# A change to a kernel

A Trainium2 kernel in Tile. Each change is traced through the code before it is run; then its result is given, and at the end why.

## The inputs

From the reference program:

~~~python
D_MODEL = 1024
BATCH = 1
SEQ = 128
DEPTH = 2
DEC_BATCH = 1
DEC_SEQ = 1024
PAST_LEN = 128
GRID_W = 64
N_EVEN = (DEPTH + 1) // 2
N_ODD = DEPTH // 2
CONV_CH = D_MODEL // 2
FOURIER_CH = D_MODEL - CONV_CH
FOURIER_GROUPS = 4
FOURIER_GROUP_CH = FOURIER_CH // FOURIER_GROUPS
SSM_GROUP_CH = 16
SSM_GROUPS = D_MODEL // SSM_GROUP_CH
SSM_STATE = 64
D_FF = ((8 * D_MODEL + 3 * 256 - 1) // (3 * 256)) * 256
N_MOD = 6
RMS_EPS = 1e-6
LAMBDA_RE_MAX = -1e-4
kernel_name = 'bidir_conv_fourier_s5_prefix_dit'
_drawn_inputs = setup_inputs
def setup_inputs(seed: int = 0) -> dict:
    key = jax.random.key(seed)
    ks = jax.random.split(key, 24)
    f32 = jnp.float32
    def nrm(k, shape, s):
        return s * jax.random.normal(k, shape, f32)
    G, P, Hg = SSM_GROUPS, SSM_STATE, SSM_GROUP_CH
    lam_shape = (N_ODD, 2, G, P)
    return {
        'x_prompt': nrm(ks[0], (BATCH, SEQ, D_MODEL), 1.0),
        'x_sample': nrm(ks[1], (DEC_BATCH, DEC_SEQ, D_MODEL), 1.0),
        'state_ssm': nrm(ks[2], (DEC_BATCH, N_ODD, 2, G, P, 2), 0.5),
        'c': nrm(ks[3], (DEC_BATCH, D_MODEL), 1.0),
        'c_ctx': nrm(ks[4], (D_MODEL,), 1.0),
        'w_ada': nrm(ks[5], (DEPTH, D_MODEL, N_MOD * D_MODEL), 0.5 * D_MODEL ** -0.5),
        'b_ada': nrm(ks[6], (DEPTH, N_MOD * D_MODEL), 0.02),
        'norm1_g': 1.0 + nrm(ks[7], (DEPTH, D_MODEL), 0.02),
        'norm2_g': 1.0 + nrm(ks[8], (DEPTH, D_MODEL), 0.02),
        'final_g': 1.0 + nrm(ks[9], (D_MODEL,), 0.02),
        'w_in_mix': nrm(ks[10], (N_EVEN, D_MODEL, 3 * CONV_CH + FOURIER_CH), D_MODEL ** -0.5),
        'w_conv': nrm(ks[11], (N_EVEN, 3, CONV_CH), 3 ** -0.5),
        'w_out_mix': nrm(ks[12], (N_EVEN, CONV_CH + FOURIER_CH, D_MODEL), (CONV_CH + FOURIER_CH) ** -0.5),
        'ssm_lambda_re': -0.5 + nrm(ks[13], lam_shape, 0.01),
        'ssm_lambda_im': math.pi * jnp.arange(P, dtype=f32) + nrm(ks[14], lam_shape, 0.01),
        'ssm_log_step': jax.random.uniform(ks[15], (N_ODD, 2, G), f32, math.log(1e-3), math.log(1e-1)),
        'ssm_b_re': nrm(ks[16], (N_ODD, 2, G, P, Hg), (2 * Hg) ** -0.5),
        'ssm_b_im': nrm(ks[17], (N_ODD, 2, G, P, Hg), (2 * Hg) ** -0.5),
        'ssm_c_re': nrm(ks[18], (N_ODD, 2, G, Hg, P), (2 * P) ** -0.5),
        'ssm_c_im': nrm(ks[19], (N_ODD, 2, G, Hg, P), (2 * P) ** -0.5),
        'ssm_d': nrm(ks[20], (N_ODD, D_MODEL), 1.0),
        'w_glu': nrm(ks[21], (N_ODD, D_MODEL, 2 * D_MODEL), D_MODEL ** -0.5),
        'w_ffn_in': nrm(ks[22], (DEPTH, D_MODEL, 2 * D_FF), D_MODEL ** -0.5),
        'w_ffn_out': nrm(ks[23], (DEPTH, D_FF, D_MODEL), D_FF ** -0.5),
    }
def setup_inputs(seed=0):
    import zlib
    import numpy as np
    out = dict(_drawn_inputs(seed))
    spreads = {}
    factors = {'norm1_g': 2.916,
     'norm2_g': 7.542,
     'final_g': 8.098,
     'ssm_lambda_re': 20.704,
     'ssm_c_re': 21.6,
     'state_ssm': 8.0,
     'ssm_c_im': 8.0}
    for name, (base, spread) in spreads.items():
        noise = np.random.default_rng([zlib.crc32(name.encode()), seed]).standard_normal(out[name].shape)
        drawn = base * np.exp(spread * noise) if base else spread * noise
        out[name] = __import__('jax').numpy.asarray(drawn.astype(out[name].dtype))
    for name, factor in factors.items():
        out[name] = (out[name] * factor).astype(out[name].dtype)
    return out
~~~

## The kernel

This version passes the check below. Parts that the changes do not touch are left out, as marked.

~~~python
import math
from contextlib import ExitStack
import numpy as np
import concourse.bass as bass
import concourse.tile as tile
from concourse import mybir
from concourse.masks import make_identity
from concourse._compat import with_exitstack
F32 = mybir.dt.float32
F32R = mybir.dt.float32r
I32 = mybir.dt.int32
AF = mybir.ActivationFunctionType
OP = mybir.AluOpType
PSUM = bass.MemoryType.PSUM
DRAM = bass.MemoryType.DRAM
D = 1024
NF = D // 128
LAT = 1024
CTX = 128
TOK = LAT + CTX
CW = 384
NCH = TOK // CW
DFF = 2816
NH = DFF // 128
GRID = 64
EPS = 1e-6
T8 = 8
NC_LAT = LAT // T8
NC_CTX = CTX // T8
UW = NC_CTX + 1 + NC_LAT
W = UW + 1
LX = NC_CTX + 1
SLOT = 8 * W
def segs(ch):
    lo, hi = ch * CW, (ch + 1) * CW
    out = []
    if lo < LAT:
        out.append((lo, min(hi, LAT), 0))
    if hi > LAT:
        out.append((max(lo, LAT), hi, 1))
    return out
@with_exitstack
# ... lines 43 to 49 left out
):
    nc = tc.nc
    V, S, G, PE = nc.vector, nc.scalar, nc.gpsimd, nc.tensor
    uid = [0]
    def nm(p):
        uid[0] += 1
        return f"{p}{uid[0]}"
    const = ctx.enter_context(tc.tile_pool(name="const", bufs=1))
    dram = ctx.enter_context(tc.tile_pool(name="dram", bufs=1, space=DRAM))
    psp = ctx.enter_context(tc.tile_pool(name="psp", bufs=1, space=PSUM))
    wp = ctx.enter_context(tc.tile_pool(name="wp", bufs=2))
    xp = ctx.enter_context(tc.tile_pool(name="xp", bufs=8))
    sqp = ctx.enter_context(tc.tile_pool(name="sqp", bufs=3))
    rqp = ctx.enter_context(tc.tile_pool(name="rqp", bufs=16))
    def bank(p="mm"):
        return psp.tile([128, 512], F32, tag="mm", name=nm(p), bufs=6)
    def aux(p="ax"):
        return psp.tile([128, 512], F32, tag="ax", name=nm(p), bufs=2)
    def xtile(p="x"):
        return xp.tile([128, TOK], F32, tag="x", name=nm(p))
    ident = const.tile([128, 128], F32, name="ident")
    make_identity(nc, ident)
    ones = const.tile([128, 1], F32, name="ones")
    V.memset(ones, 1.0)
    vec_a = const.tile([128, 96], F32, name="vec_a")
    vec_b = const.tile([128, 64], F32, name="vec_b")
    modt = [const.tile([128, 48, 2], F32, name=f"modt{l}") for l in range(2)]
    scale_t = [const.tile([128, 4, 8, 2], F32, name=f"scalet{l}") for l in range(2)]
    cond = const.tile([128, 8, 32], F32, name="cond")
    sel = const.tile([128, 2], F32, name="sel")
    N1, N2, FG, WC = 0, 16, 32, 40
    NVB = 52
    def load_w(src, k0, nk, c0, ncol):
        raw = wp.tile([128, 1024], F32, tag="wraw", name=nm("wraw"))
        r3 = raw[:, :nk * ncol].rearrange("p (k c) -> p k c", k=nk)
        nc.sync.dma_start(r3, src[k0 * 128:(k0 + nk) * 128, c0:c0 + ncol].rearrange("(k p) c -> p k c", p=128))
        hi = wp.tile([128, 1024], F32R, tag="whi", name=nm("whi"))
        lo = wp.tile([128, 1024], F32R, tag="wlo", name=nm("wlo"))
        n = nk * ncol
        S.activation(hi[:, :n], raw[:, :n], AF.Copy)
        V.tensor_sub(lo[:, :n], raw[:, :n], hi[:, :n].bitcast(F32))
        return (hi[:, :n].rearrange("p (k c) -> p k c", k=nk), lo[:, :n].rearrange("p (k c) -> p k c", k=nk))
    def mm3(ps, w, wk, wc, xs, start, stop):
        wh = w[0][:, wk, wc:wc + 128]
        wl = w[1][:, wk, wc:wc + 128]
        PE.matmul(ps, wh, xs[0], start=start, stop=False)
        PE.matmul(ps, wh, xs[1], start=False, stop=False)
        PE.matmul(ps, wl, xs[0], start=False, stop=stop)
    def gemm_tile(w, wc, h, ch):
        ps = bank()
        for k in range(NF):
            mm3(ps[:, :CW], w, k, wc, h[k][ch], k == 0, k == NF - 1)
        return ps[:, :CW]
    class Pools:
        def __init__(self, hp, act, tmp, nt=4, na=24, ns=0):
            self.hp, self.act, self.tmp, self.nt, self.na, self.ns = hp, act, tmp, nt, na, ns
        def a(self, p, dt=F32):
            return self.act.tile([128, CW], dt, tag="a", name=nm(p), bufs=self.na)
        def h(self, p, dt=F32):
            return self.hp.tile([128, CW], dt, tag="h", name=nm(p), bufs=48)
        def s(self, p, dt=F32):
            return self.act.tile([128, CW], dt, tag="s", name=nm(p), bufs=self.ns) if self.ns else self.a(p, dt)
        def t(self, p):
            return self.tmp.tile([128, CW], F32, tag="tmp", name=nm(p), bufs=self.nt)
        def pair(self, p, src, lo_eng=None, alloc=None):
            alloc = alloc or self.h
            hi, lo = alloc(p + "h", F32R), alloc(p + "l", F32R)
            S.activation(hi, src, AF.Copy)
            (lo_eng or V).tensor_sub(lo, src, hi.bitcast(F32))
            return hi, lo
    def rsqrt(v, n):
        i1 = rqp.tile([128, 12], I32, tag="rq", name=nm("rq"))
        i2 = rqp.tile([128, 12], I32, tag="rq", name=nm("rq"))
        a = rqp.tile([128, 12], F32, tag="rq", name=nm("rq"))
        V.tensor_scalar(i1[:, :n], v.bitcast(I32), 1, None, op0=OP.arith_shift_right)
        V.tensor_scalar(i2[:, :n], i1[:, :n], -1.0, 1597463007.0, op0=OP.mult, op1=OP.add)
        y = i2[:, :n].bitcast(F32)
        for _ in range(3):
            V.tensor_mul(a[:, :n], y, y)
            V.scalar_tensor_tensor(a[:, :n], a[:, :n], -0.5, v, op0=OP.mult, op1=OP.mult)
            V.scalar_tensor_tensor(y, a[:, :n], 1.5, y, op0=OP.add, op1=OP.mult)
        return y
    class Norm:
        def __init__(self, P):
            self.P, self.r, self.sq = P, {}, {}
            self.ssq = [sqp.tile([128, CW], F32, tag="ssq", name=nm("ssq")) for _ in range(NCH)]
        def add(self, xt, f, ch):
            lo, hi = ch * CW, (ch + 1) * CW
            if f == 0:
                S.activation(self.ssq[ch], xt[:, lo:hi], AF.Square)
                return
            sq = self.P.s("sq")
            S.activation(sq, xt[:, lo:hi], AF.Square)
            if f < NF - 1:
                G.tensor_add(self.ssq[ch], self.ssq[ch], sq)
            else:
                self.sq[ch] = sq
        def finish(self, ch):
            ps = aux("nst")
            sq = self.sq.pop(ch)
            for j in range(3):
                for part in (self.ssq[ch], sq):
                    PE.matmul(ps[:, j:j + 1], part[:, j * 128:(j + 1) * 128], ones, start=part is not sq, stop=part is sq)
            v = rqp.tile([128, 12], F32, tag="rq", name=nm("v"))
            V.tensor_scalar(v[:, :3], ps[:, :3], 1.0 / D, EPS, op0=OP.mult, op1=OP.add)
            self.r[ch] = rsqrt(v[:, :3], 3)
        def scale(self, ch):
            return spread(self.r[ch])
    def spread(r):
        rb = aux("nrb")
        for j in range(3):
            PE.transpose(rb[:, j * 128:(j + 1) * 128], r[:, j:j + 1].to_broadcast([128, 128]), ident)
        return rb
    def modulated(P, rb, ch, xs, l, which, h):
        sc = scale_t[l]
        lo, hi = ch * CW, (ch + 1) * CW
        for f in range(NF):
            t = P.t("t")
            V.tensor_mul(t, xs[f][:, lo:hi], rb[:, :CW])
            for a, b, s in segs(ch):
                S.activation(t[:, a - lo:b - lo], t[:, a - lo:b - lo], AF.Identity,
                             scale=sc[:, which, f, s:s + 1], bias=modt[l][:, 24 * which + f, s:s + 1])
            h[f][ch] = P.pair("h", t, G if f % 2 else V)
    def newh():
        return [[None] * NCH for _ in range(NF)]
    def vectors(P):
        ra = P.t("ra")[:, :128]
        nc.scalar.dma_start(ra[:96], b_ada.rearrange("l (r p) -> (l r) p", p=128))
        pa = aux()
        PE.transpose(pa[:, :96], ra[:96], ident[:96, :96])
        V.tensor_copy(vec_a, pa[:, :96])
        rb = P.t("rb")[:, :128]
        nc.scalar.dma_start(rb[0:8], c.rearrange("o (r p) -> (o r) p", p=128))
        nc.scalar.dma_start(rb[8:16], c_ctx.rearrange("(r p) -> r p", p=128))
        nc.scalar.dma_start(rb[16:32], norm1_g.rearrange("l (r p) -> (l r) p", p=128))
        nc.scalar.dma_start(rb[32:48], norm2_g.rearrange("l (r p) -> (l r) p", p=128))
        nc.scalar.dma_start(rb[48:56], final_g.rearrange("(r p) -> r p", p=128))
        nc.scalar.dma_start(rb[56:68], w_conv.rearrange("o t (r p) -> (o t r) p", p=128))
        pb = aux()
        PE.transpose(pb[:, :68], rb[:68], ident[:68, :68])
        V.tensor_copy(vec_b[:, :NVB], pb[:, 16:68])
        V.memset(cond, 0.0)
        S.activation(cond[:, :, 0:2], pb[:, :16].rearrange("p (s k) -> p k s", s=2), AF.Silu)
        V.memset(sel, 0.0)
        for j in range(4):
            V.tensor_copy(sel[32 * j:32 * j + 2, :], ident[32 * j:32 * j + 2, 32 * j:32 * j + 2])
    def ada_slice(P, l, s, eng=None):
        ps = aux("ada")
        for k in range(8):
            raw = P.s("araw")
            (eng or nc.sync).dma_start(raw, w_ada[l, k * 128:(k + 1) * 128, s * CW:(s + 1) * CW])
            j = k % 4
            PE.matmul(ps[32 * j:32 * j + 32, :CW], cond[:, k, :], raw, start=(k < 4), stop=(k >= 4))
        row = P.t("arow")
        S.activation(row, ps[:, :CW], AF.Copy)
        po = aux("adat")
        for i in range(3):
            PE.matmul(po[:, 2 * i:2 * i + 2], row[:, 128 * i:128 * i + 128], sel, start=True, stop=True)
        V.tensor_add(modt[l][:, 3 * s:3 * s + 3, :], po[:, :6].rearrange("p (i s) -> p i s", s=2),
                     vec_a[:, 48 * l + 3 * s:48 * l + 3 * s + 3, None].to_broadcast([128, 3, 2]))
    def ada_load(pool, l, s):
        raw = pool.tile([128, 8, 128], F32, tag="araw", name=nm("araw"), bufs=1)
        nc.scalar.dma_start(raw, w_ada[l, :, s * 128:s * 128 + 128].rearrange("(k p) c -> p k c", p=128))
        return raw
    def ada_block(P, l, s, raw):
        ps = aux("ada")
        for k in range(8):
            j = k % 4
            PE.matmul(ps[32 * j:32 * j + 32, :128], cond[:, k, :], raw[:, k, :], start=(k < 4), stop=(k >= 4))
        row = P.t("arow")[:, :128]
        S.activation(row, ps[:, :128], AF.Copy)
        po = aux("adat")
        PE.matmul(po[:, 0:2], row, sel, start=True, stop=True)
        V.tensor_scalar(modt[l][:, s, :], po[:, 0:2], vec_a[:, 48 * l + s:48 * l + s + 1], None, op0=OP.add)
    def ada_scale(l, which):
        V.tensor_scalar(scale_t[l][:, which], modt[l][:, 24 * which + 8:24 * which + 16, :], 1.0, None, op0=OP.add)
        g0 = (N1 if which == 0 else N2) + 8 * l
        V.tensor_mul(scale_t[l][:, which], scale_t[l][:, which],
                     vec_b[:, g0:g0 + 8, None].to_broadcast([128, 8, 2]))
    def gate(l, which, f, s):
        return modt[l][:, 24 * which + 16 + f, s:s + 1]
    sgn_col = const.tile([128, 1], F32, name="sgn_col")
    nc.scalar.dma_start(sgn_col, dft_edge)
    def mixer(P, big, x, h, norm2, hn):
        def bslot(p):
            return big.tile([128, TOK], F32, tag="b", name=nm(p))
        small = P.tmp.tile([128, 256], F32, tag="dsm", name="dsm", bufs=1)
        nc.scalar.dma_start(small, dft_small)
        z = []
        zps = P.tmp.tile([128, 512], F32, tag="zps", name="zps", bufs=1)
        zed = P.tmp.tile([128, 4, 2], F32, tag="zed", name="zed", bufs=1)
        s_l = 1.0 / math.sqrt(LAT * 128)
        def four_in(i):
            w = load_w(w_in_mix[0], 0, NF, 1536 + i * 128, 128)
            ft = bslot("f")
            for ch in range(NCH):
                S.activation(ft[:, ch * CW:(ch + 1) * CW], gemm_tile(w, 0, h, ch), AF.Copy)
            fo = bslot("ff")
            V.tensor_add(fo[:, 1:512], ft[:, 1:512], ft[:, 1023:512:-1])
            V.tensor_copy(fo[:, 0:513:512], ft[:, 0:513:512])
            V.memset(fo[:, 513:514], 0.0)
            V.tensor_sub(fo[:, 514:1025], ft[:, 1:512], ft[:, 1023:512:-1])
            return ft, fo
        def channel_dft(i, ft, fo):
            zt = [P.a("z") for _ in range(3)]
            for g in range(3):
                ps = aux("cd")
                for j in range(3):
                    q = 3 * g + j
                    src = ft[:, LAT:TOK] if q == 8 else fo[:, q * 128 + (q >= 4):q * 128 + 128 + (q >= 4)]
                    PE.matmul(ps[:, j * 128:(j + 1) * 128], src, small[:, 128:256] if 4 <= q < 8 else small[:, 0:128],
                              start=True, stop=True)
                S.activation(zt[g], ps[:, :CW], AF.Copy)
            ps = aux("cd")
            PE.matmul(ps[:, :128], ft[:, LAT:TOK], small[:, 128:256], start=True, stop=True)
            PE.matmul(ps[:, 128:129], small[:, :128], fo[:, 512:513], start=True, stop=True)
            S.activation(zps[:, i * 128:(i + 1) * 128], ps[:, :128], AF.Copy, scale=-1.0)
            S.activation(zed[:, i, 0:1], ps[:, 128:129], AF.Copy, scale=s_l)
            S.activation(zed[:, i, 1:2], ps[:, 128:129], AF.Copy, scale=-s_l)
            z.append([zt[q // 3][:, (q % 3) * 128:(q % 3 + 1) * 128] for q in range(9)])
        def conv_part(i):
            wg = load_w(w_in_mix[0], 0, NF, i * 128, 128)
            wv = load_w(w_in_mix[0], 0, NF, 1024 + i * 128, 128)
            qs = []
            for ch in range(NCH):
# ... lines 275 to 279 left out
                for a, b, s in segs(ch):
# ... lines 281 to 285 left out
                    V.scalar_tensor_tensor(qv[:, :, :wd - 1], pv[:, :, 1:], vec_b[:, WC + 8 + i:WC + 9 + i],
                                           qv[:, :, :wd - 1], op0=OP.mult, op1=OP.add)
                qs.append(q)
            wo = load_w(w_in_mix[0], 0, NF, 512 + i * 128, 128)
            for ch in range(NCH):
# ... lines 291 to 301 left out
        for i in range(1, 4):
            ada_slice(P, 0, 8 + 2 * i, nc.scalar)
            cv.append(conv_part(i))
            ada_slice(P, 0, 9 + 2 * i, nc.scalar)
        ada_scale(0, 1)
        dc = [bslot("dc") for _ in range(4)]
        for half in range(2):
            for m, src in enumerate((dft_cos, dft_sin)):
                nc.scalar.dma_start(dc[2 * m + half][:, :1024].rearrange("p (k c) -> p k c", k=2),
                                    src[half * 256:(half + 1) * 256].rearrange("(k p) c -> p k c", p=128))
# ... lines 312 to 334 left out
        for ch in range(NCH):
            for o in range(NF):
                w = load_w(w_out_mix[0], 0, NF, o * 128, 128)
                update(x, o, ch, gemm_tile(w, 0, y, ch), 0, 0)
                norm2.add(x[o], o, ch)
                if ch and o == 0:
                    norm2.finish(ch - 1)
                if ch and o == 1:
                    modulated(P, norm2.scale(ch - 1), ch - 1, x, 0, 1, hn)
        norm2.finish(NCH - 1)
        modulated(P, norm2.scale(NCH - 1), NCH - 1, x, 0, 1, hn)
    def update(x, o, ch, ps, l, which):
        for a, b, s in segs(ch):
            V.scalar_tensor_tensor(x[o][:, a:b], ps[:, a - ch * CW:b - ch * CW], gate(l, which, o, s),
                                   x[o][:, a:b], op0=OP.mult, op1=OP.add)
    def ffn(P, l, x, h, norm_next, steps=None, nsteps=0, at_end=None, per_chunk=None):
        hid = {}
        done = [0.0, 0.0]
        def pump(work):
            done[0] += work
            while steps is not None and done[1] < nsteps * min(1.0, done[0] / (NH * NCH * 2 * 24 + NH * NF * NCH * 3)):
                done[1] += 1
                next(steps, None)
        def inner(j):
            wg = load_w(w_ffn_in[l], 0, NF, j * 128, 128)
            wu = load_w(w_ffn_in[l], 0, NF, DFF + j * 128, 128)
            hid[j] = []
            for ch in range(NCH):
                sg = P.t("sg")
                S.activation(sg, gemm_tile(wg, 0, h, ch), AF.Silu)
                pump(24)
                V.tensor_mul(sg, sg, gemm_tile(wu, 0, h, ch))
                hid[j].append(P.pair("hid", sg, alloc=P.a))
                pump(24)
        def outer(j0, last):
# ... lines 370 to 372 left out
            for o, ch in order:
# ... lines 374 to 377 left out
                if last:
                    norm_next.add(x[o], o, ch)
                    if ch and o == 2:
                        norm_next.finish(ch - 1)
                    if ch and o == 4 and per_chunk:
                        per_chunk(ch - 1)
                    if ch == NCH - 1 and o == NF - 1:
                        norm_next.finish(ch)
                pump(6)
            hid.pop(j0), hid.pop(j0 + 1)
        for j in range(NH):
            inner(j)
            if j >= 2 and j % 2 == 0:
                outer(j - 2, False)
        if steps is not None:
# ... lines 393 to 397 left out
    rho = const.tile([128, 64], F32, name="rho")
    e_d = dram.tile([8, 2, 128, 1024], F32, name="e_d")
    f_d = dram.tile([8, 2, 128, 1024], F32, name="f_d")
    t_d = dram.tile([8, 2, 128, 8 * W], F32, name="t_d")
    m_d = dram.tile([8, 16, T8, 8, 128], F32, name="m_d")
    u_d = dram.tile([8, 128, T8, UW], F32, name="u_d")
    yd_d = dram.tile([8, 128, T8, UW], F32, name="yd_d")
    x_d = dram.tile([8, 128, TOK], F32, name="x_d")
    def exp_poly(P, x, n):
        def t(p, dt=F32):
            return P.s(p, dt)[:, :n]
# ... lines 409 to 412 left out
        V.tensor_scalar(k, k, -12582912.0, None, op0=OP.add)
        yield
        V.scalar_tensor_tensor(r, k, -0.693359375, xc, op0=OP.mult, op1=OP.add)
        V.scalar_tensor_tensor(r, k, 2.12194440e-4, r, op0=OP.mult, op1=OP.add)
        cs = [1.0 / math.factorial(i) for i in range(8)]
        V.tensor_scalar(p, r, cs[7], None, op0=OP.mult)
        for i in range(6, 0, -1):
            V.scalar_tensor_tensor(p, p, cs[i], r, op0=OP.add, op1=OP.mult)
            if i % 3 == 1:
                yield
        V.tensor_scalar(k, k, 127.0, 8388608.0, op0=OP.add, op1=OP.mult)
        V.tensor_copy(ki, k)
        V.scalar_tensor_tensor(p, p, 1.0, ki.bitcast(F32), op0=OP.add, op1=OP.mult)
        return p
    def sincos(P, a, n):
        def t(p):
            return P.s(p)[:, :n]
# ... lines 430 to 433 left out
        for bits in (8, 8, 8):
            e = math.floor(math.log2(rest))
            q = 2.0 ** (e - bits + 1)
            parts.append(math.floor(rest / q) * q)
            rest -= parts[-1]
        parts.append(rest)
        V.tensor_scalar(k, a, 1.0 / two_pi, 12582912.0, op0=OP.mult, op1=OP.add)
        V.tensor_scalar(k, k, -12582912.0, None, op0=OP.add)
        V.scalar_tensor_tensor(r, k, -parts[0], a, op0=OP.mult, op1=OP.add)
        yield
        for q in parts[1:]:
            V.scalar_tensor_tensor(r, k, -q, r, op0=OP.mult, op1=OP.add)
        yield
        V.tensor_mul(z, r, r)
        c_s = [(-1.0) ** i / math.factorial(2 * i + 1) for i in range(9)]
        c_c = [(-1.0) ** i / math.factorial(2 * i) for i in range(10)]
        V.tensor_scalar(sn, z, c_s[8], None, op0=OP.mult)
        for i in range(7, 0, -1):
            V.scalar_tensor_tensor(sn, sn, c_s[i], z, op0=OP.add, op1=OP.mult)
            if i % 3 == 1:
                yield
        V.scalar_tensor_tensor(sn, sn, 1.0, r, op0=OP.add, op1=OP.mult)
        V.tensor_scalar(cn, z, c_c[9], None, op0=OP.mult)
        for i in range(8, 0, -1):
            V.scalar_tensor_tensor(cn, cn, c_c[i], z, op0=OP.add, op1=OP.mult)
            if i % 3 == 1:
                yield
        V.tensor_scalar(cn, cn, 1.0, None, op0=OP.add)
        return sn, cn
    def state_layout(dst0, dst1, dup):
        ps = aux("sl")
        PE.transpose(ps[:, :128], dup, ident)
        V.tensor_copy(dst0, ps[0:64, 0:64])
        V.tensor_copy(dst1, ps[64:128, 64:128])
    class Tables:
        def __init__(self, pool):
            def t(n, k):
                return pool.tile([128, k, 64], F32, name=n, bufs=1)
            self.pf = [t("pf0", 10), t("pf1", 10)]
            self.pe = [t("pe0", 8), t("pe1", 8)]
            self.t2 = [t("t20", 8), t("t21", 8)]
            self.w = [t("w0", 1), t("w1", 1)]
        def build(self, P, pool):
            def sm(p, k=1):
                return pool.tile([128, k, 64], F32, tag=p, name=nm(p), bufs=1)
            lam = []
            for i, src in enumerate((ssm_lambda_re, ssm_lambda_im)):
                dup = pool.tile([128, 128], F32, tag="dup", name=nm("dup"), bufs=2)
# ... lines 482 to 484 left out
                state_layout(lm[0:64, 0, :], lm[64:128, 0, :], dup)
                lam.append(lm)
            st = sm("st")
            for d in range(2):
                nc.scalar.dma_start(st[64 * d:64 * d + 64, 0, :],
                                    ssm_log_step[0, d:d + 1, :].to_broadcast([64, 64]))
            yield
            step = yield from exp_poly(P, st[:, 0, :], 64)
            V.tensor_scalar(lam[0], lam[0], -1e-4, None, op0=OP.min)
            ang, a4 = sm("ang", 11), sm("a4", 4)
# ... lines 495 to 498 left out
            for m in range(1, 4):
                V.tensor_scalar(a4[:, m, :], a4[:, 0, :], float(2 ** m), None, op0=OP.mult)
            yield
            pw = [sm("pw0", 9), sm("pw1", 9)]
            mag = (yield from exp_poly(P, a4.rearrange("p k g -> p (k g)"), 256)).rearrange("p (k g) -> p k g", g=64)
            V.tensor_copy(rho, mag[:, 3, :])
            V.memset(pw[0][:, 0, :], 1.0)
            V.memset(pw[1][:, 0, :], 0.0)
            yield
            for r0, r1 in ((0, 4), (4, 8), (8, 11)):
                n = (r1 - r0) * 64
                sn, cn = yield from sincos(P, ang[:, r0:r1, :].rearrange("p k g -> p (k g)"), n)
                for m in range(r0, r1):
                    s1 = sn[:, (m - r0) * 64:(m - r0 + 1) * 64]
# ... lines 513 to 516 left out
                    if m >= 3:
                        V.tensor_copy(self.t2[0][:, m - 3, :], c1)
                        V.tensor_copy(self.t2[1][:, m - 3, :], s1)
                yield
            tm = sm("tm")
            for e, i, j in ((3, 2, 1), (5, 4, 1), (6, 4, 2), (7, 4, 3)):
# ... lines 523 to 527 left out
                V.tensor_add(pw[1][:, e, :], pw[1][:, e, :], tm[:, 0, :])
                yield
            for i in range(2):
                V.memset(self.pf[i][0:64, 9, :], 0.0)
# ... lines 532 to 550 left out
            V.tensor_mul(self.w[1], self.w[1], dn)
            yield
    def cmul(dst, a, b, c, d, tmp, op):
        V.tensor_mul(dst, a, b)
        V.tensor_mul(tmp, c, d)
        V.tensor_tensor(dst, dst, tmp, op=op)
    def table_steps(P, pool, tb):
        dcol = pool.tile([64, 32], F32, name="dcol", bufs=1)
        idb = pool.tile([64, 16], F32, name="idb", bufs=1)
# ... lines 560 to 563 left out
        def wt(p):
            return pool.tile([128, CW], F32, tag="wt", name=nm(p), bufs=4)
        def fetch(f):
            raw, nat = [], []
            for i in range(2):
                br = pool.tile([128, 8, 16], F32, tag=f"br{i}", name=nm("br"), bufs=1)
                cn = P.s("cn")[:, :128]
                for d in range(2):
                    bsrc = (ssm_b_re, ssm_b_im)[i]
                    csrc = (ssm_c_re, ssm_c_im)[i]
                    nc.scalar.dma_start(br[64 * d:64 * d + 64], bsrc[0, d, 8 * f:8 * f + 8].rearrange("g p c -> p g c"))
                    nc.scalar.dma_start(cn[:, 64 * d:64 * d + 64],
                                        csrc[0, d, 8 * f:8 * f + 8].rearrange("g c p -> (g c) p"))
                raw.append(br)
                nat.append(cn)
            return raw, nat
        def prepare(f, raw, nat):
            ps = aux("ct")
            ct, bb = [], []
            for i in range(2):
                PE.transpose(ps[:, 128 * i:128 * i + 128], nat[i], ident)
            for i in range(2):
                ctt = pool.tile([128, 8, 16], F32, tag=f"ct{i}", name=nm("ct"), bufs=1)
                S.activation(ctt.rearrange("p g c -> p (g c)"), ps[:, 128 * i:128 * i + 128], AF.Copy)
                ct.append(ctt)
                bb.append(pool.tile([128, 8, 16], F32, tag=f"bb{i}", name=nm("bb"), bufs=1))
            w = [tb.w[i][:, 0, 8 * f:8 * f + 8, None].to_broadcast([128, 8, 16]) for i in range(2)]
            tmp = P.s("tb")[:, :128].rearrange("p (g c) -> p g c", c=16)
            cmul(bb[0], raw[0], w[0], raw[1], w[1], tmp, OP.subtract)
            cmul(bb[1], raw[0], w[1], raw[1], w[0], tmp, OP.add)
            return ct, bb
        def batch(f, q, ct, bb):
            g0, l0 = 8 * f + 2 * q, 2 * q
            B = [bb[i][:, l0:l0 + 2, :, None].to_broadcast([128, 2, 16, 8]) for i in range(2)]
            C = [ct[i][:, l0:l0 + 2, None, :].to_broadcast([128, 2, 10, 16]) for i in range(2)]
            pe = [tb.pe[i][:, :, g0:g0 + 2].rearrange("p t g -> p g t")[:, :, None, :].to_broadcast([128, 2, 16, 8])
                  for i in range(2)]
            pf = [tb.pf[i][:, :, g0:g0 + 2].rearrange("p t g -> p g t")[:, :, :, None].to_broadcast([128, 2, 10, 16])
                  for i in range(2)]
            e = [wt("e")[:, :256].rearrange("p (g c t) -> p g c t", g=2, t=8) for _ in range(2)]
            tmp = P.s("tm")[:, :256].rearrange("p (g c t) -> p g c t", g=2, t=8)
            cmul(e[0], pe[0], B[0], pe[1], B[1], tmp, OP.subtract)
            yield
            cmul(e[1], pe[0], B[1], pe[1], B[0], tmp, OP.add)
            yield
            fx = [wt("fx")[:, :320].rearrange("p (g t c) -> p g t c", g=2, t=10) for _ in range(2)]
            tmp = P.s("tm")[:, :320].rearrange("p (g t c) -> p g t c", g=2, t=10)
            cmul(fx[0], C[0], pf[0], C[1], pf[1], tmp, OP.subtract)
            yield
            V.tensor_mul(fx[1], C[0], pf[1])
            V.tensor_mul(tmp, C[1], pf[0])
            fl = fx[1].rearrange("p g t c -> p (g t c)")
            V.scalar_tensor_tensor(fl, fl, -1.0, tmp.rearrange("p g t c -> p (g t c)"), op0=OP.mult, op1=OP.subtract)
            ps = aux("et")
            for i in range(2):
                for g in range(2):
                    PE.transpose(ps[:, 256 * i + 128 * g:256 * i + 128 * g + 128],
                                 e[i][:, g].rearrange("p c t -> p (c t)"), ident)
            for i in range(2):
                eo = P.s("eo")[:, :256]
                S.activation(eo, ps[:, 256 * i:256 * i + 256], AF.Copy)
                nc.sync.dma_start(e_d[f, i, :, l0 * 128:l0 * 128 + 256], eo)
            yield
            tt = [wt("tt")[:, :2 * W].rearrange("p (g c) -> p g c", g=2) for _ in range(2)]
            V.memset(tt[0][:, :, 0:1], 1.0)
            V.memset(tt[1][:, :, 0:1], 0.0)
            t2 = [tb.t2[i][:, :, g0:g0 + 2].rearrange("p k g -> p g k") for i in range(2)]
            for i in range(2):
                V.tensor_copy(tt[i][:, :, 1:2], t2[i][:, :, 0:1])
            def level(k):
                n = min(2 ** k, W - 2 ** k)
                o = 2 ** k
                cb = [t2[i][:, :, k:k + 1].to_broadcast([128, 2, n]) for i in range(2)]
                tmp = P.s("tm")[:, :2 * n].rearrange("p (g c) -> p g c", g=2)
                cmul(tt[0][:, :, o:o + n], tt[0][:, :, 0:n], cb[0], tt[1][:, :, 0:n], cb[1], tmp, OP.subtract)
                cmul(tt[1][:, :, o:o + n], tt[1][:, :, 0:n], cb[0], tt[0][:, :, 0:n], cb[1], tmp, OP.add)
            level(1)
            for i in range(2):
                fo = P.s("fo")[:, :256]
                S.activation(fo.rearrange("p (g c t) -> p g t c", g=2, c=16), fx[i][:, :, 1:9, :], AF.Copy)
                nc.sync.dma_start(f_d[f, i, :, l0 * 128:l0 * 128 + 256], fo)
            pk = [aux("pk"), aux("pk")]
            for d, s0 in ((0, 0), (1, 2)):
                for g in range(2):
                    for i in range(2):
                        PE.matmul(pk[d][32 * g:32 * g + 16, 0:128], bb[i][64 * d:64 * d + 64, l0 + g, :],
                                  fx[i][64 * d:64 * d + 64, g, s0:s0 + 8, :].rearrange("p t c -> p (t c)"),
                                  start=(i == 0), stop=(i == 1))
            yield
            for k in (2, 3, 4):
                level(k)
                yield
            ko = P.s("ko")
            for g in range(2):
                r = slice(32 * g, 32 * g + 16)
                S.activation(ko[r, 0:128], pk[1][r, 0:128], AF.Copy)
                S.activation(ko[r, 128:240], pk[0][r, 16:128], AF.Copy)
                V.tensor_add(ko[r, 112:128], ko[r, 112:128], pk[0][r, 0:16])
                V.scalar_tensor_tensor(ko[r, 112:128], idb[r, :], dcol[r, g0 // 2:g0 // 2 + 1], ko[r, 112:128],
                                       op0=OP.mult, op1=OP.add)
                ko4 = ko[r, 0:240].rearrange("p (l c) -> p l c", c=16)
                for t0 in (0, 3, 6):
                    nt = min(3, T8 - t0)
                    mo = P.s("mo")
                    for t in range(t0, t0 + nt):
                        S.activation(mo[r, (t - t0) * 128:(t - t0) * 128 + 128].rearrange("p (c t) -> p t c", c=16),
                                     ko4[:, 7 - t:15 - t, :], AF.Copy)
                    nc.sync.dma_start(m_d[f, :, t0:t0 + nt, l0 + g, :],
                                      mo[r, :nt * 128].rearrange("p (t n) -> p t n", t=nt))
            yield
            for k in (5, 6, 7):
                level(k)
                yield
            for i in range(2):
                nc.sync.dma_start(t_d[f, i, :, l0 * W:(l0 + 2) * W], tt[i].rearrange("p g c -> p (g c)"))
        nxt = fetch(0)
        raw, ns = ada_load(pool, 1, 0), 0
        for f in range(8):
            ct, bb = prepare(f, *nxt)
            yield
            for q in range(4):
                if q == 1 and f < 7:
                    nxt = fetch(f + 1)
                yield from batch(f, q, ct, bb)
                for _ in range(1 + q % 2):
                    ada_block(P, 1, ns, raw)
                    ns += 1
                    yield
                    if ns < 48:
                        raw = ada_load(pool, 1, ns)
    class S5In:
        def __init__(self, pool, x, norm):
            self.pool, self.x, self.norm = pool, x, norm
            self.us = [pool.tile([128, SLOT], F32, tag=tag, name=nm("u"), bufs=S5.BUFS[tag])[:, :T8 * UW]
                       .rearrange("p (t c) -> p t c", t=T8) for tag in ("D", "D", "D", "D", "re", "re", "re", "tp")]
            for f in range(NF):
                self.last = G.memset(self.us[f][:, :, NC_CTX:LX], 0.0)
        def chunk(self, ch, then=None):
            lo, hi = ch * CW, (ch + 1) * CW
            rb = self.norm.scale(ch)
            for f in range(NF):
                t = self.pool.tile([128, CW], F32, tag="t", name=nm("t"), bufs=4)
                V.tensor_mul(t, self.x[f][:, lo:hi], rb[:, :CW])
                for a, b, s in segs(ch):
                    c0 = 0 if s else LX + a // T8
                    S.activation(self.us[f][:, :, c0:c0 + (b - a) // T8],
                                 t[:, a - lo:b - lo].rearrange("p (c t) -> p t c", t=T8), AF.Identity,
                                 scale=scale_t[1][:, 0, f, s:s + 1], bias=modt[1][:, f, s:s + 1])
                if ch == NCH - 1:
                    nc.sync.dma_start(u_d[f], self.us[f])
                    if f < 2:
                        then(f)
    class S5:
        def __init__(self, pool, x):
            self.pools, self.x = [pool], x
            self.st, self.e, self.tab, self.u, self.m, self.d0, self.zp = {}, {}, {}, {}, {}, {}, {}
            self.smask = pool.tile([128, W], F32, name="smask", bufs=1)
            G.memset(self.smask, 1.0)
            G.memset(self.smask[:, 0:1], 0.0)
            G.memset(self.smask[0:64, LX:LX + 1], 0.0)
            G.memset(self.smask[64:128, NC_LAT + 1:NC_LAT + 2], 0.0)
            for f in range(2):
                self.load_t(f)
            self.decay(0)
        def begin(self, P, pool):
            self.P = P
            self.pools.append(pool)
            self.fin = [P.tmp.tile([128, 64], F32, name=f"fin{i}", bufs=1) for i in range(2)]
            self.fz = [[P.tmp.tile([128, 1024], F32, name=f"fz{d}{i}", bufs=1) for i in range(2)] for d in range(2)]
            self.load_e(0)
        def states(self):
            P = self.P
            self.h0 = [P.tmp.tile([128, 2, 64], F32, name=f"h0{i}", bufs=1) for i in range(2)]
            nat = P.t("nat")[:, :128].rearrange("p (s r) -> p s r", r=2)
            nc.scalar.dma_start(nat, state_ssm[0, 0].rearrange("d g p r -> (d g) p r"))
            for i in range(2):
                dup = P.t("dup")[:, :128]
                for q in range(2):
                    S.activation(dup[:, 64 * q:64 * q + 64], nat[:, :, i], AF.Copy)
                G.memset(self.h0[i], 0.0)
                state_layout(self.h0[i][0:64, 1, :], self.h0[i][64:128, 0, :], dup)
            for i in range(2):
# ... lines 746 to 750 left out
        BUFS = {"U": 3, "T": 4, "d0": 2, "D": 4, "re": 3, "tp": 1, "yz": 4}
        def t(self, tag, p):
            return self.pools[tag in ("U", "yz")].tile([128, SLOT], F32, tag=tag, name=nm(p),
                                                                         bufs=self.BUFS[tag])
        @staticmethod
        def g3(t, w=W):
            return t[:, :8 * w].rearrange("p (g c) -> p g c", g=8)
        def load_e(self, f):
            e = []
            for i in range(2):
                et = wp.tile([128, 1024], F32, tag=("wraw", "whi")[i], name=nm("E"))
                nc.sync.dma_start(et, e_d[f, i])
                e.append(et)
            self.e[f] = e
        def load_t(self, f):
            tt = []
            for i in range(2):
                ttt = self.t("T", "T")
                nc.sync.dma_start(ttt, t_d[f, i])
                tt.append(ttt)
            self.tab[f] = tt
        def load_in(self, f):
            u = self.t("U", "U")
            nc.sync.dma_start(self.g3(u, UW), bass.AP(tensor=u_d.tensor, offset=u_d[f].offset,
                                                      ap=[[UW, 128], [16 * T8 * UW, 8], [1, UW]]))
            self.u[f] = self.g3(u, UW)
        def load_out(self, f):
            m = wp.tile([128, 1024], F32, tag="wlo", name=nm("M"))
            nc.sync.dma_start(m, m_d[f].rearrange("c t g n -> (c t) (g n)"))
            for d in range(2):
                for i in range(2):
                    nc.sync.dma_start(self.fz[d][i][64 * d:64 * d + 64], f_d[f, i, 64 * d:64 * d + 64])
            self.m[f] = m
        def decay(self, f):
            d0 = self.t("d0", "d0")
            for g in range(8):
                S.activation(self.g3(d0)[:, g, :], self.smask, AF.Copy, scale=rho[:, 8 * f + g:8 * f + g + 1])
            self.d0[f] = d0
        def front(self, f):
            u3 = self.u[f]
            e, tt = self.e.pop(f), self.tab.pop(f)
            ds = [self.t("D", "D") for _ in range(2)]
            for i in range(2):
# ... lines 794 to 806 left out
        def rot(self, tt, a, b, op_re, op_im):
            re, tmp = self.t("re", "re"), self.t("tp", "tp")
            V.tensor_mul(re, tt[0], a)
            V.tensor_mul(tmp, tt[1], b)
            V.tensor_tensor(re, re, tmp, op=op_re)
            V.tensor_mul(b, tt[0], b)
            V.tensor_mul(a, tt[1], a)
            V.tensor_tensor(b, b, a, op=op_im)
            return re, b
        def scan(self, f):
            tt, ds = self.st[f]
            d0 = self.d0.pop(f)
            r = self.rot(tt, ds[0], ds[1], OP.add, OP.subtract)
            for i in range(2):
                V.tensor_tensor_scan(r[i], d0, r[i], 0.0, op0=OP.mult, op1=OP.add)
            z = self.rot(tt, r[0], r[1], OP.subtract, OP.add)
            self.st[f] = z
        def back(self, f):
            z, u3, m = self.st.pop(f), self.u.pop(f), self.m.pop(f)
            yt = self.t("yz", "y")
            for b0, nb in ((0, 3), (3, 3), (6, 2)):
# ... lines 828 to 846 left out
        def gelu(self, f):
            zt = xtile("z")
            zv = self.g3(self.zp.pop(f), UW)
            S.activation(zt[:, :LAT].rearrange("p (t c) -> p t c", t=T8), zv[:, :, LX:], AF.Gelu_apprx_tanh)
            S.activation(zt[:, LAT:].rearrange("p (t c) -> p t c", t=T8), zv[:, :, :NC_CTX], AF.Gelu_apprx_tanh)
            return zt
        def spill(self, f):
            xs = self.t("yz", "xs")
            for a, b in ((0, LAT), (LAT, TOK)):
                G.tensor_scalar(xs[:, a:b].rearrange("p (t c) -> p t c", t=T8),
                                self.x[f][:, a:b].rearrange("p (c t) -> p t c", t=T8), 1.0, 0.0, op0=OP.mult, op1=OP.add)
            nc.gpsimd.dma_start(x_d[f], xs[:, :TOK])
        def run(self, after):
            z = []
            self.front(0)
            for f in range(NF):
# ... lines 863 to 874 left out
                if f > 1:
                    z.append(self.gelu(f - 2))
                with tc.issue_after(after.ins if hasattr(after, "ins") else after):
                    self.spill(f)
# ... lines 879 to 881 left out
    def states_out(P, fin):
        st = P.t("st")[0:64, :256].rearrange("g (d p r) -> g d p r", d=2, r=2)
        for i in range(2):
            ps = aux("fin")
            PE.transpose(ps[:64, :128], fin[i], ident)
            V.tensor_copy(st[:, :, :, i], ps[:64, :128].rearrange("g (d p) -> g d p", d=2))
        nc.sync.dma_start(new_state[0, 0].rearrange("d g p r -> g d (p r)"),
                          st.rearrange("g d p r -> g d (p r)"))
    def glu(P, z, x, norm, hn):
        for ch in range(NCH):
            for i in range(NF):
# ... lines 893 to 902 left out
                norm.add(x[i], i, ch)
                if ch and i == 0:
                    norm.finish(ch - 1)
                    modulated(P, norm.scale(ch - 1), ch - 1, x, 1, 1, hn)
        norm.finish(NCH - 1)
        modulated(P, norm.scale(NCH - 1), NCH - 1, x, 1, 1, hn)
    def final_out(P, op, norm, x, ch):
        r = norm.r[ch]
        lo = ch * CW
        for half in range(2):
# ... lines 913 to 919 left out
            for j in range(3):
                o = op.tile([128, 512], F32, tag="o", name=nm("o"))
# ... lines 922 to 934 left out
    with ExitStack() as right:
        hp = right.enter_context(tc.tile_pool(name="hp", bufs=1, side="right", reuse_waits="tile"))
        with tc.tile_pool(name="act0", bufs=1, reuse_waits="tile") as act, \
                tc.tile_pool(name="tmp0", bufs=2, reuse_waits="tile") as tmp0, tc.tile_pool(name="big0", bufs=5, reuse_waits="tile") as big0:
            P = Pools(hp, act, tmp0, 3)
            vectors(P)
            raws = []
            v9 = rqp.tile([128, 12], F32, tag="rq", name="v9")
            for i in range(9):
                r = [P.a("xr") for _ in range(3)]
                src = x_sample[0, i * 128:(i + 1) * 128, :] if i < 8 else x_prompt[0]
                for q in range(3):
                    n = min(CW, D - q * CW)
                    nc.sync.dma_start(r[q][:, :n], src[:, q * CW:q * CW + n])
                raws.append(r)
            for s in range(6):
                ada_slice(P, 0, s)
            for i in range(9):
                sq = big0.tile([128, TOK], F32, tag="b", name=nm("sq"))
# ... lines 954 to 981 left out
        with tc.tile_pool(name="act1", bufs=1, reuse_waits="tile") as act, \
                tc.tile_pool(name="tmp1", bufs=2, reuse_waits="tile") as tmp1, tc.tile_pool(name="tab", bufs=1, reuse_waits="tile") as tab:
            P = Pools(hp, act, tmp1, 3, 18, 5)
            n3 = Norm(P)
            tb = Tables(tab)
            def fill():
                with tc.tile_pool(name="tb0", bufs=5, reuse_waits="tile") as tb0:
                    yield from tb.build(P, tb0)
                with tc.tile_pool(name="wk", bufs=1, reuse_waits="tile") as wk:
                    g = table_steps(P, wk, tb)
                    yield from g
                    ada_scale(1, 0)
                    ada_scale(1, 1)
                    yield
            s5 = {}
            def at_end():
                right.pop_all().close()
                s5["big"] = right.enter_context(tc.tile_pool(name="big1", bufs=1, side="right", reuse_waits="tile"))
                s5["run"] = S5(s5["big"], x)
                s5["in"] = S5In(s5["big"], x, n3)
            def per_chunk(ch):
                s5["in"].chunk(ch)
# ... lines 1004 to 1008 left out
        with tc.tile_pool(name="big2", bufs=1, reuse_waits="tile") as big2, \
                tc.tile_pool(name="tmp2", bufs=2, reuse_waits="tile") as tmp2:
            P = Pools(None, None, tmp2)
# ... lines 1012 to 1017 left out
    with tc.tile_pool(name="hp1", bufs=1, side="right", reuse_waits="tile") as hp, \
            tc.tile_pool(name="act2", bufs=1, reuse_waits="tile") as act, tc.tile_pool(name="tmp3", bufs=2, reuse_waits="tile") as tmp3, \
            tc.tile_pool(name="outp", bufs=6, reuse_waits="tile") as outp:
        P = Pools(hp, act, tmp3)
# ... lines 1022 to 1037 left out
        ffn(P, 1, x, h, n5, per_chunk=lambda ch: final_out(P, outp, n5, x, ch))
# ... lines 1039 to 1052 left out
_INS = ['x_prompt', 'x_sample', 'state_ssm', 'c', 'c_ctx', 'w_ada', 'b_ada', 'norm1_g', 'norm2_g', 'final_g',
        'w_in_mix', 'w_conv', 'w_out_mix', 'ssm_lambda_re', 'ssm_lambda_im', 'ssm_log_step',
        'ssm_b_re', 'ssm_b_im', 'ssm_c_re', 'ssm_c_im', 'ssm_d', 'w_glu', 'w_ffn_in', 'w_ffn_out']
_OUTS = [('y_prompt', (1, 128, 1024)), ('y_sample', (1, 1024, 1024)), ('new_state', (1, 1, 2, 64, 64, 2))]
def kernel(**inputs):
    import concourse.bacc as _bacc
    from concourse.bass_utils import run_bass_kernel_spmd as _run
    nc = _bacc.Bacc("TRN2", target_bir_lowering=False, num_devices=1)
    arrays, args = {}, {}
    data = [(n, np.ascontiguousarray(inputs[n])) for n in _INS] + list(dft_constants().items())
    for name, a in data:
        arrays[f"in_{name}_dram"] = a
        args[name] = nc.dram_tensor(f"in_{name}_dram", a.shape, mybir.dt.from_np(a.dtype), kind="ExternalInput").ap()
    for name, shape in _OUTS:
        args[name] = nc.dram_tensor(f"out_{name}_dram", shape, F32, kind="ExternalOutput").ap()
# ... lines 1068 to 1072 left out
~~~

## The check

Each version is built for the chip and then run in the instruction-level simulator with its race detector on. The run must end, and the outputs must be finite and agree with the reference within bounds. A version can fail by a data race, a semaphore race, a deadlock, NaN or inf, wrong values, a read of memory that it has not written, or a refusal by the build. The simulator fills memory that was never written with NaN and refuses most reads of bytes that still belong to an earlier tile. Tile gives a tile its slot at its first write; tiles of one tag take their slots in the order in which the code first writes them, while other ready work may be reordered; a deadlock over slots is found when the kernel is built.

## Change 1, to the kernel above

~~~diff
--- before.py
+++ after.py
@@ -216,8 +216,9 @@
         for k in range(8):
             j = k % 4
             PE.matmul(ps[32 * j:32 * j + 32, :128], cond[:, k, :], raw[:, k, :], start=(k < 4), stop=(k >= 4))
-        row = P.t("arow")[:, :128]
+        row = P.s("arow")[:, :128]
         S.activation(row, ps[:, :128], AF.Copy)
+        yield
         po = aux("adat")
         PE.matmul(po[:, 0:2], row, sel, start=True, stop=True)
         V.tensor_scalar(modt[l][:, s, :], po[:, 0:2], vec_a[:, 48 * l + s:48 * l + s + 1], None, op0=OP.add)
@@ -614,6 +615,7 @@
             V.tensor_mul(tmp, C[1], pf[0])
             fl = fx[1].rearrange("p g t c -> p (g t c)")
             V.scalar_tensor_tensor(fl, fl, -1.0, tmp.rearrange("p g t c -> p (g t c)"), op0=OP.mult, op1=OP.subtract)
+            yield
             ps = aux("et")
             for i in range(2):
                 for g in range(2):
@@ -623,7 +625,6 @@
                 eo = P.s("eo")[:, :256]
                 S.activation(eo, ps[:, 256 * i:256 * i + 256], AF.Copy)
                 nc.sync.dma_start(e_d[f, i, :, l0 * 128:l0 * 128 + 256], eo)
-            yield
             tt = [wt("tt")[:, :2 * W].rearrange("p (g c) -> p g c", g=2) for _ in range(2)]
             V.memset(tt[0][:, :, 0:1], 1.0)
             V.memset(tt[1][:, :, 0:1], 0.0)
@@ -642,6 +643,9 @@
                 fo = P.s("fo")[:, :256]
                 S.activation(fo.rearrange("p (g c t) -> p g t c", g=2, c=16), fx[i][:, :, 1:9, :], AF.Copy)
                 nc.sync.dma_start(f_d[f, i, :, l0 * 128:l0 * 128 + 256], fo)
+            yield
+            level(2)
+            yield
             pk = [aux("pk"), aux("pk")]
             for d, s0 in ((0, 0), (1, 2)):
                 for g in range(2):
@@ -649,8 +653,7 @@
                         PE.matmul(pk[d][32 * g:32 * g + 16, 0:128], bb[i][64 * d:64 * d + 64, l0 + g, :],
                                   fx[i][64 * d:64 * d + 64, g, s0:s0 + 8, :].rearrange("p t c -> p (t c)"),
                                   start=(i == 0), stop=(i == 1))
-            yield
-            for k in (2, 3, 4):
+            for k in (3, 4, 5):
                 level(k)
                 yield
             ko = P.s("ko")
@@ -670,27 +673,30 @@
                                      ko4[:, 7 - t:15 - t, :], AF.Copy)
                     nc.sync.dma_start(m_d[f, :, t0:t0 + nt, l0 + g, :],
                                       mo[r, :nt * 128].rearrange("p (t n) -> p t n", t=nt))
-            yield
-            for k in (5, 6, 7):
+            for k in (6, 7):
                 level(k)
                 yield
             for i in range(2):
                 nc.sync.dma_start(t_d[f, i, :, l0 * W:(l0 + 2) * W], tt[i].rearrange("p g c -> p (g c)"))
         nxt = fetch(0)
-        raw, ns = ada_load(pool, 1, 0), 0
+        raw, ns, ada = ada_load(pool, 1, 0), 0, []
         for f in range(8):
             ct, bb = prepare(f, *nxt)
             yield
             for q in range(4):
                 if q == 1 and f < 7:
                     nxt = fetch(f + 1)
-                yield from batch(f, q, ct, bb)
-                for _ in range(1 + q % 2):
-                    ada_block(P, 1, ns, raw)
-                    ns += 1
+                for i, _ in enumerate(batch(f, q, ct, bb)):
+                    if ada and i in (0, 2):
+                        next(ada.pop(), None)
+                    if i == 0 or (i == 9 and q % 2):
+                        ada.append(ada_block(P, 1, ns, raw))
+                        next(ada[0])
+                        ns += 1
+                        if ns < 48:
+                            raw = ada_load(pool, 1, ns)
                     yield
-                    if ns < 48:
-                        raw = ada_load(pool, 1, ns)
+        next(ada.pop(), None)
     class S5In:
         def __init__(self, pool, x, norm):
             self.pool, self.x, self.norm = pool, x, norm
~~~

### Trace

1. The hunks in order.
   - `ada_block`: `row` moves from tag "tmp" (3 slots in this phase) to tag "s" (5 slots). A `yield` after the copy of `ps` makes the function a generator.
   - `batch`, first hunk: a `yield` comes before `ps = aux("et")`.
   - The `yield` after the `eo` stores goes.
   - After the `fo` stores: `yield`, `level(2)`, `yield`, then the `pk` matmuls.
   - The `yield` after the `pk` matmuls goes, and the loop becomes k = 3, 4, 5.
   - After `ko`/`mo` the `yield` goes, and the loop becomes k = 6, 7.
   - Driver: `ada` holds a started block, finished at i = 0 or 2 and started at i = 0 or at i = 9 for odd q. `ada_load` follows each start, and a final `next(ada.pop(), None)` is added.

2. Yields in the new `batch`. After e[0]: 0. After e[1]: 1. After fx[0]: 2. After fx[1]: 3. After `fo`: 4. After `level(2)`: 5. After levels 3, 4, 5: 6, 7, 8. After levels 6, 7: 9, 10. That is 11 yields, so i = 9 exists and falls after `ko` and `level(6)`.

3. Does every block start and finish exactly once? First trip, f=0 q=0: at i=0 `ada` is empty, block 0 is appended, and `next(ada[0])` runs its 8 matmuls and the copy. ns becomes 1 and raw 1 is loaded. At i=2 `ada.pop()` resumes block 0, which writes `modt[1][:, 0, :]` and ends; the default None absorbs StopIteration. For q=1, i=0 starts block 1, i=2 finishes it, and i=9 starts block 2. For q=2, i=0 first pops and finishes block 2, leaving the list empty, so `ada[0]` is the new block 3. q=3 starts blocks 4 and 5. That is six per f.

4. Middle and last trips. f=1 q=0 i=0 finishes block 5 and starts block 6. The total is 8·6 = 48. At f=7 q=3 i=9 block 47 starts, ns is 48, and no load follows. The list is not empty after the loops, so the final `ada.pop()` cannot raise and column 47 is written. `ada_scale(1, 0)` and `ada_scale(1, 1)` come after `yield from g`, so they read complete `modt[1]`. The arguments `s` and `raw` are bound at the call, so the later rebinding of `raw` and `ns` does not reach a suspended block.

5. Is raw overwritten before it is used? Its tag "araw" has one slot. All eight matmuls reading `raw[:, k, :]` precede the new `yield`, and `ada_load` follows `next(ada[0])`. The new load is a new tile whose first write waits for those reads. The second half reads only `row`, `sel` and `vec_a`.

6. Can `row`, held over yields, exhaust the five slots of tag "s" and give a deadlock? `fetch` takes two for `cn` before batch q=1, and they live until `prepare` of the next f.
   - i=0 start: `cn` 2, the e `tmp` 1, `row` 1, so 4.
   - Between yields 1 and 2 the e `tmp` is dead and the fx `tmp` live: again 4. The `row` is read at i=2, and fx[1] then uses its `tmp`.
   - i=9 start: `cn` 2, `row` 1, then `level(7)` tmp 1: 4.
   - Next batch, i=0: the old `row` is read first, and only then is the new one written: 4 before and 4 after.
   - Across an f border: `cn` 2 and `row` 1 enter `prepare`; the transposes end `cn`, then "tb" makes 2. `fetch` itself runs before q=1, and q=0 leaves no `row` alive.
   - `ko` with one `mo` and `cn` 2 makes 4; no `row` is alive between yields 8 and 9.
   The largest live count in code order is 4 of 5, so no tile needs a slot whose last reader comes later in the code.

7. Other users of "s" in that window: the printed `inner` takes tags "tmp" and "a". `Norm.add` takes `P.s("sq")`, but only under `if last`. Whether the steps are drained before that call is in left-out lines 393 to 397. They are not changed, and `at_end` closing pools that `P` uses fits a drain before it. Nothing printed puts an extra holder there.

8. PSUM, tag "ax", two slots. The `ps` of an ada block is written and copied before the yield, so nothing stays held in PSUM. `po` is written and read in one piece at i=0 or i=2, or for block 47 in the final `next(ada.pop(), None)`. The et tile is likewise allocated and emptied without a yield between. The two `pk` tiles live from after yield 5 until `ko`, between yields 8 and 9. Within a batch, ada activity occurs only at i = 0, 2 and 9, outside that window; the final `next(ada.pop(), None)` comes after the last batch. The hold covers yields 6, 7, 8 where it covered four before. No third aux tile is asked for from these generators.

9. Banks and accumulation bits. The groups in the ada `ps` run over four quadrants, with `start=(k < 4)` on each one's first matmul and `stop` on its second. The Trainium skill's PSUM page states that clearing acts per bank and quadrant, so the four do not disturb each other. The move of `row` touches none of this. `pk` groups sit at partitions 0 and 32, each pair closed before the next.

10. Tag "wt", four slots, six tiles a batch. e[0], e[1] are last read by the et transposes; `tt` is first written after them in the code. fx[0], fx[1] now live past `level(2)` to the `pk` matmuls. Live then: fx 2 and tt 2, exactly 4. The next batch's e tiles need fx dead, which `pk` and the `fo` copies gave; its fx tiles need tt dead, which the `t_d` stores just before give. No fifth is needed.

11. Is the table still complete? W = 16 + 1 + 128 + 1 = 146. Columns 0 and 1 are set, level 1 fills 2 to 3, level 2 fills 4 to 7, 3 to 15, 4 to 31, 5 to 63, 6 to 127. Level 7 has n = min(128, 18) = 18 and fills 128 to 145. Each level runs once, ascending, before the `t_d` stores. `level` is defined before `level(1)`.

12. Operands. `P.s` gives [128, 384] F32 in SBUF, sliced to 128 columns: the same shape, dtype and memory as before for the ScalarE copy and the fp32 matmul. The copy writes all of `row[:, :128]` before `po` reads it.

13. Fewer steps: per f it was 1 + 48 + 6 = 55 yields, now 1 + 44 = 45, so 360 against 440. An `nsteps` that counts more only exhausts the generator sooner, and `next(steps, None)` tolerates that. The `wk` pool closes sooner, still inside `tab`.

14. Are other callers of `ada_block` left that would silently do nothing as a generator? Every printed call is the driver's; layer 0 uses `ada_slice`. The 48 blocks cover layer 1.

15. Forecast: the counts close and no ordering is lost. The riskiest new access is the read of `row` in "s" after one or two intervening yields; it is closed by four live tiles of five and by `next(ada.pop(), None)` running before the next `append`. What remains are the unseen lines around the drain. A pass is expected.

Verdict before the run: it passes the check (chance of passing: 91 in 100).

### Result

The version passed the check.

## Why change 1 passed

A near version read memory that it had not written, or went out of bounds:

~~~text
RuntimeError: Attempt to read data for sbuf tensor modt1_85 (id: 11) accessed memory that's partially uninitialized
~~~

From that version to this one:

~~~diff
--- before.py
+++ after.py
@@ -680,5 +680,5 @@
                 nc.sync.dma_start(t_d[f, i, :, l0 * W:(l0 + 2) * W], tt[i].rearrange("p g c -> p (g c)"))
         nxt = fetch(0)
-        raw, ns = ada_load(pool, 1, 0), 0
+        raw, ns, ada = ada_load(pool, 1, 0), 0, []
         for f in range(8):
             ct, bb = prepare(f, *nxt)
@@ -688,13 +688,14 @@
                     nxt = fetch(f + 1)
                 for i, _ in enumerate(batch(f, q, ct, bb)):
+                    if ada and i in (0, 2):
+                        next(ada.pop(), None)
                     if i == 0 or (i == 9 and q % 2):
-                        ada = ada_block(P, 1, ns, raw)
-                        next(ada)
+                        ada.append(ada_block(P, 1, ns, raw))
+                        next(ada[0])
                         ns += 1
-                    elif i == 2 or (i == 11 and q % 2):
-                        next(ada, None)
                         if ns < 48:
                             raw = ada_load(pool, 1, ns)
                     yield
+        next(ada.pop(), None)
     class S5In:
         def __init__(self, pool, x, norm):
~~~

Each `ada_block` is now cut at its `yield`. The write of its column of `modt[1]` happens only if the generator is resumed.

The new `batch` yields 11 times, at i = 0 to 10. A block started at i = 9 therefore has no later resume point in its own batch. `if ada and i in (0, 2): next(ada.pop(), None)` finishes it at i = 0 of the next batch, before the next `append`. `next(ada.pop(), None)` after the loops finishes block 47. All 48 columns are written before `ada_scale(1, 0)`.

The near version waited for `i == 11`, which never comes, and `ada = ada_block(P, 1, ns, raw)` then dropped the suspended block. Blocks 2 and 5 of every six were lost, 16 columns in all. This matches the message that `modt1_85` is "partially uninitialized".

In the near version `ada_load` also ran only in that `elif`, so the block after each i = 9 start would reuse the previous `raw`. The list form loads right after each start. That second fault is read from the code; no run shows it.

The deciding rule comes from the code (Python generator order and the yield count). The checker's refusal of unwritten bytes comes from the message.

On a chip. No chip run of this version is shown, and a pass in the simulator leaves that open.

The trace in hindsight. The forecast was right. Steps 2 to 4 decided it: 11 yields, the i = 9 block finished at the next i = 0, block 47 by the last pop.

Step 15 is false in "after one or two intervening yields". A block started at i = 0 waits over two driver yields. One started at i = 9 also waits over two, or three across an f border, where the `yield` after `prepare` is added. The slot count is unaffected.

Step 7 rests on left-out lines and a guess ("fits a drain before it"). Step 13's remark on `nsteps` rests on an unprinted value.

The pass settles that the build found no deadlock over the "s", "wt" and "ax" slots, and that no column of `modt[1]` was left unwritten when read.

To carry over. When a helper becomes a generator resumed at fixed indices of another generator, count the latter's yields and check that every started instance is resumed before its handle is replaced, the last one after the loop included.
